# A change to a kernel

A Trainium2 kernel in Tile. Each change is traced through the code before it is run; then its result is given, and at the end why.

## The inputs

From the reference program:

~~~python
D_MODEL = 1024
BATCH = 1
SEQ = 1024
DEPTH = 1
DEC_BATCH = 8
DEC_SEQ = 8
PAST_LEN = 256
PAGE_SIZE = 128
RET_HEADS = 4
RET_DK = 128
RET_DV = 256
RET_QK = RET_HEADS * RET_DK
RET_V = RET_HEADS * RET_DV
RET_CHUNK = 128
ROPE_BASE = 10000.0
POOL_WINDOWS = (2, 4, 8, 16)
POOL_GROUPS = 4
POOL_GDIM = 128
POOL_WIDTH = POOL_GROUPS * POOL_GDIM
POOL_BUF = 15
NSA_HEADS = 8
NSA_KV_HEADS = 2
NSA_GROUP = NSA_HEADS // NSA_KV_HEADS
NSA_DH = 64
NSA_WIDTH = NSA_HEADS * NSA_DH
NSA_KV = NSA_KV_HEADS * NSA_DH
L_CMP = 32
L_SEL = 64
N_SEL = 16
WINDOW = 512
Q_BLOCK = 128
FORCE_SCORE = 1e4
N_BUCKETS = 32
MAX_DIST = 128
EPS = 1e-6
IN_SIZES = (RET_QK, RET_QK, RET_V, RET_V,
            POOL_WIDTH, POOL_WIDTH,
            NSA_WIDTH, NSA_KV, NSA_KV, NSA_KV, NSA_KV, NSA_KV, NSA_KV, 3 * NSA_HEADS, NSA_WIDTH,
            3 * D_MODEL)
D_IN = sum(IN_SIZES)
kernel_name = "hybrid_retention_pool_nsa_decoder_step"
~~~

The reference program's inputs, by name, type and shape:

~~~text
x_prompt: float32 [1, 1024, 1024]
x_sample: float32 [8, 8, 1024]
state_ret: float32 [1, 8, 4, 128, 256]
state_pool: float32 [1, 8, 15, 512]
cache_win: float32 [1, 8, 256, 2, 2, 64]
cache_cmp: float32 [1, 20, 128, 2, 2, 64]
cache_sel: float32 [1, 20, 128, 2, 2, 64]
page_table: int32 [8, 2]
norm_gain: float32 [1, 1024]
w_in: float32 [1, 1024, 8984]
w_pool: float32 [1, 4, 128, 128]
pool_scale: float32 [1, 512]
pe_cmp: float32 [1, 32, 2, 2, 64]
w_ck: float32 [1, 64, 64]
w_cv: float32 [1, 64, 64]
w_br_a: float32 [1, 1024, 1024]
w_br_b: float32 [1, 512, 1024]
w_br_c: float32 [1, 512, 1024]
w_out: float32 [1, 1024, 1024]
rel_bias: float32 [32, 8]
final_gain: float32 [1024]
~~~

## The kernel

This version passes the check below. Parts that the changes do not touch are left out, as marked.

~~~python
import math
from collections import deque
from contextlib import ExitStack
import numpy as np
import concourse.bass as bass
import concourse.tile as tile
from concourse import mybir
F32 = mybir.dt.float32
F16 = mybir.dt.float16
BF16 = mybir.dt.bfloat16
I32 = mybir.dt.int32
AF = mybir.ActivationFunctionType
ALU = mybir.AluOpType
PSUM = bass.MemoryType.PSUM
DRAM = bass.MemoryType.DRAM
P = 128
NTOK = 1088
NT = 9
NKT = 8
KSEG = ((0, 384), (384, 384), (768, 320))
N_EARLY = 2
NHL, NPT = 2, 2
LAG = 2
ND = (4,)*8
GA2 = 6
NSTAGE = 4
NEG = -1.0e30
CLAMP = -1.0e29
LOW = -3.0e38
LN_PS = math.log(1024.0)
LMIN = 1024.0e-30
WS = 64.0
IWS = 1.0 / 64.0
Y0 = 1040
NY = 2048
C_RET = 0
C_RG = 2048
C_PU = 3072
C_PG = 3584
C_NQ = 4096
C_KV = 4608
C_NG = 5400
C_MG = 5912
def _bucket(dist):
    n = np.maximum(dist, 0)
    nf = np.maximum(n, 1).astype(np.float32)
    large = 16 + (np.log(nf / np.float32(16)) / np.float32(math.log(8.0)) * np.float32(16)).astype(np.int32)
    return np.where(n < 16, n, np.minimum(large, 31))
def shape_constants():
    f32 = np.float32
    c = {}
    c["c_ident"] = np.eye(P, dtype=f32)
    a4 = np.zeros((P, 4), f32)
    a4[np.arange(P), np.arange(P) // 32] = 1.0 / 32
# ... lines 55 to 63 left out
    pos = np.concatenate([np.arange(1024), np.tile(256 + np.arange(8), 8)]).astype(f32)
# ... lines 65 to 92 left out
    c["c_pcnt"] = pc.astype(f32)
    return c
class Kern:
    def __init__(self, ctx, tc, d, stage=99):
        self.tc = tc
        self.nc = tc.nc
        self.d = d
        self.ctx = ctx
        self.stage = stage
        self.n = 0
        self.wq = tc.nc.sync
        self.post = None
    def nm(self, s):
        self.n += 1
        return f"{s}_{self.n}"
    def pool(self, es, name, bufs=1, space=None, side=None):
        kw = {"reuse_waits": "tile"}
        if space is not None:
            kw["space"] = space
        if side is not None:
            kw["side"] = side
        return es.enter_context(self.tc.tile_pool(name=name, bufs=bufs, **kw))
    def run(self):
        ctx = self.ctx
        right = ExitStack()
        self.setup(ctx)
        with ExitStack() as es:
            self.kvstore(es)
            with ExitStack() as e1:
                self.phase_kv(e1)
            rp = self.pool(right, "gate", side="right")
            self.ga = [rp.tile([P, GA2, 17, 2, 64], F16, name="ga")]
            self.gc = rp.tile([P, 4, 17, 2, 64], F16, name="gc")
            with ExitStack() as e1:
                sp = self.pool(e1, "attw", bufs=2)
                ps = self.pool(e1, "aps", bufs=1, space=PSUM)
                self.wq = self.nc.scalar
                deque(self.silu_c(sp, self.gc, C_NG, ps), 0)
                fill = self.silu_c(sp, self.ga[0], C_RG, ps)
                self.prompt_attention(sp, ps, fill)
                with self.tc.issue_after(self.after.ins):
                    deque(fill, 0)
                self.wq = self.nc.sync
        if GA2 < 8:
            self.ga.append(self.pool(right, "gate2", side="right").tile([P, 8 - GA2, 17, 2, 64], F16, name="ga2"))
        with ExitStack() as eo:
            self.smc = self.pool(eo, "smc")
            with ExitStack() as es:
                self.retention(es, self.pool(es, "rps", bufs=1, space=PSUM))
            self.gb = self.pool(right, "gbp", side="right").tile([P, 4, 17, 2, 64], F16, name="gb")
            with ExitStack() as es:
                ps = self.pool(es, "sps", bufs=1, space=PSUM)
                sp = self.pool(es, "smp", bufs=1)
                pool = self.pooling(es, ps)
                next(pool)
                self.sample_attention(sp, ps)
                next(pool, None)
        with ExitStack() as es:
            self.output(es, right)
        if self.post:
            self.post(self)
    def wsplit(self, hi, lo, raw):
        nc = self.nc
        nc.scalar.activation(hi, raw, AF.Copy, scale=WS)
        nc.vector.scalar_tensor_tensor(lo, raw, WS, hi, op0=ALU.mult, op1=ALU.subtract)
    def load_c(self, *srcs):
        nc = self.nc
        raw = self.wp.tile([P, 1024], F32, tag="raw", name=self.nm("raw"), bufs=2)
        o = 0
        for src in srcs:
            n = src.shape[0]
            self.wq.dma_start(raw[:, o:o + n].rearrange("p (k c) -> p k c", c=P),
                              src.rearrange("(k p) c -> p k c", p=P))
            o += n
        hi = self.wp.tile([P, 8, P], F16, tag="whi", name=self.nm("whi"), bufs=2)
        lo = self.wp.tile([P, 8, P], F16, tag="wlo", name=self.nm("wlo"), bufs=2)
        self.wsplit(hi.rearrange("p k c -> p (k c)"), lo.rearrange("p k c -> p (k c)"), raw)
        return hi, lo
    def load_t(self, pool, cols, tag, bufs, out=None, spare=(), between=None):
        nc = self.nc
        n = sum(x[1] for x in cols)
        hi, lo = out or [pool.tile([P, 8, n], F16, tag=tag + x, name=self.nm(tag + x), bufs=bufs) for x in "hl"]
        w = self.d["w_in"][0]
        for k in range(8):
            if between and k == 4:
                between()
            if 3 <= k < 3 + len(spare):
                raw = spare[k - 3]
            else:
                raw = self.wp.tile([P, 1024], F32, tag="raw", name=self.nm("raw"), bufs=2)
            o = 0
            for c0, m in cols:
                nc.sync.dma_start(raw[:, o:o + m], w[k * P:(k + 1) * P, c0:c0 + m])
                o += m
            self.wsplit(hi[:, k, :], lo[:, k, :], raw[:, :n])
        return hi, lo
    def proj_t(self, out, hi, lo, t, c0, n):
        nc = self.nc
        m = self.tm(t)
        if t == 8:
            return self.cols2(out, self.xh[:, :, 1024:NTOK], self.xl[:, :, 1024:NTOK], hi, lo, c0, n)
        for k in range(8):
            xh = self.xh[:, k, t * P:t * P + m]
            xl = self.xl[:, k, t * P:t * P + m]
            nc.tensor.matmul(out, xh, hi[:, k, c0:c0 + n], start=(k == 0), stop=False)
            nc.tensor.matmul(out, xh, lo[:, k, c0:c0 + n], start=False, stop=False)
            nc.tensor.matmul(out, xl, hi[:, k, c0:c0 + n], start=False, stop=(k == 7))
    def cols2(self, out, xh, xl, hi, lo, c0, n):
        nc = self.nc
        n2 = n // 2
        for k in range(8):
            for a, b, c in ((xh, hi, 0), (xh, lo, 1), (xl, hi, 2)):
                for s in range(2):
                    cs = slice(c0 + s * n2, c0 + s * n2 + n2)
                    nc.tensor.matmul(out[s * 64:s * 64 + 64, :n2], a[:, k, :], b[:, k, cs],
                                     start=(k == 0 and c == 0), stop=(k == 7 and c == 2), tile_position=(0, s * 64))
    def proj_c(self, out, hi, lo, s0, n, ks=range(8)):
        nc = self.nc
        for k in ks:
            xh = self.xh[:, k, s0:s0 + n]
            xl = self.xl[:, k, s0:s0 + n]
            nc.tensor.matmul(out, hi[:, k, :], xh, start=(k == 0), stop=False)
            nc.tensor.matmul(out, hi[:, k, :], xl, start=False, stop=False)
            nc.tensor.matmul(out, lo[:, k, :], xh, start=False, stop=(k == 7))
    def evac(self, out, c0, ps, n, m):
        nc = self.nc
        if m == P:
            nc.scalar.activation(out[:, c0:c0 + n], ps[:, :n], AF.Copy, scale=IWS)
            return
        for s in range(2):
            nc.scalar.activation(out[:64, c0 + s * (n // 2):c0 + (s + 1) * (n // 2)], ps[s * 64:s * 64 + 64, :n // 2],
                                 AF.Copy, scale=IWS)
    @staticmethod
    def tm(t):
        return 64 if t == 8 else P
    def setup(self, es):
        nc, d = self.nc, self.d
        self.cp = self.pool(es, "const")
        self.pp = self.pool(es, "persist")
        self.wp = self.pool(es, "wpipe")
        self.dr = self.pool(es, "scratch", space=DRAM)
        cp = self.cp
        self.ident = cp.tile([P, P], F32, name="ident")
        self.id16 = cp.tile([P, P], F16, name="id16")
        self.a4 = cp.tile([P, 4], F32, name="a4")
        self.half = cp.tile([P, 1], F32, name="half")
        nc.vector.memset(self.half, -0.5)
        self.xh = self.pp.tile([P, 8, NTOK], F16, name="xh")
        self.xl = self.pp.tile([P, 8, NTOK], F16, name="xl")
    def norm_tile(self, xp, ps, gain, t):
        nc, d = self.nc, self.d
        m = self.tm(t)
        x = xp.tile([P, 1024], F32, tag="x", name=self.nm("x"), bufs=2)
# ... lines 246 to 255 left out
        xs = xp.tile([P, 1024], F32, tag="xs", name=self.nm("xs"), bufs=2)
        ss = xp.tile([P, 2], F32, tag="ss", name=self.nm("ss"), bufs=2)
# ... lines 258 to 267 left out
        for q in range(2):
            tp = ps.tile([P, 4, P], F32, tag="tk", name=self.nm("tp"), bufs=2)
# ... lines 270 to 276 left out
    def rsqrt(self, out, ss, scale):
        nc = self.nc
        m = out.shape[0]
        nc.vector.tensor_scalar(out, ss, scale, 1e-6, op0=ALU.mult, op1=ALU.add)
        nc.gpsimd.tensor_tensor(out, out, self.half[:m], op=ALU.pow)
    def kvstore(self, es):
        self.ac = self.pool(es, "attc")
        ac = self.ac
        self.kst = ac.tile([P, 8, 1024], F16, name="kst")
        self.qst = ac.tile([P, 8, 1024], F16, name="qst")
        self.vst = ac.tile([P, 8, 2, 2, 2, 64], F16, name="vst")
        self.kcst = ac.tile([P, 2, 2, 32], F16, name="kcst")
        self.vbd = ac.tile([P, 2, 2, 4, 64], F16, name="vbd")
        self.lnb = ac.tile([P, 1], F32, name="lnb")
        self.tnear = ac.tile([P, 8, 256], F32, name="tnear")
        self.tcmp = ac.tile([P, 8, 60], F32, name="tcmp")
        self.cfar = ac.tile([P, 8], F32, name="cfar")
        self.gate = ac.tile([P, 8, 24], F32, name="gate")
        self.wmask = ac.tile([P, P], BF16, name="wmask")
        self.idb = ac.tile([P, P], BF16, name="idb")
        pp = self.pp
        self.kns = pp.tile([P, 4, 64], F16, name="kns")
        self.vns = pp.tile([P, 2, 2, 64], F16, name="vns")
        self.qsts = pp.tile([P, 2, 8, 8, 8], F16, name="qsts")
        self.gates = pp.tile([P, 4, 3], F32, name="gates")
        self.pm = pp.tile([P, 2], F32, name="pm")
        self.wckd = pp.tile([P, 2, 64], F32, name="wckd")
        self.wcvd = pp.tile([P, 64], F32, name="wcvd")
        self.btab = self.dr.tile([8, NY], F32, name="btab")
    def bias_tables(self, bp, ps):
        nc, d = self.nc, self.d
        rb = bp.tile([33, 32], F32, name="rb", bufs=1)
# ... lines 309 to 311 left out
        pt = ps.tile([P, 512], F32, tag="pj", name="btp", bufs=3)
        oh = []
        for s in range(4):
            oh.append(bp.tile([33, 512], F32, tag="oh", name=self.nm("oh"), bufs=4))
# ... lines 316 to 318 left out
        bt = bp.tile([P, 512], F32, name="bt", bufs=1)
# ... lines 320 to 322 left out
        wm = bp.tile([P, P], F32, name="wm", bufs=1)
# ... lines 324 to 327 left out
        cf = bp.tile([P, 8], F32, name="cf", bufs=1)
        nc.sync.dma_start(cf, d["rel_bias"][31:32, :].broadcast_to([P, 8]))
        nc.vector.tensor_scalar(self.cfar, cf, 8.0, None, op0=ALU.mult)
        for c in range(4):
            tr = bp.tile([P, 2, 256], F32, tag="tr", name=self.nm("tr"), bufs=1)
# ... lines 333 to 336 left out
        tcr = bp.tile([P, 8, 10], F32, name="tcr", bufs=1)
# ... lines 338 to 341 left out
    def cmp_weights(self, bp, ps):
        nc, d = self.nc, self.d
        pe = bp.tile([32, 256], F32, name="pe", bufs=1)
        nc.sync.dma_start(pe, d["pe_cmp"][0].rearrange("l a g d -> l (a g d)"))
        pt = ps.tile([P, 2], F32, tag="cm", name="pmps")
        for a in range(2):
            nc.tensor.matmul(pt[:, a:a + 1], pe[:, a * P:(a + 1) * P], self.a4[:32, 0:1], start=True, stop=True)
        nc.vector.tensor_copy(self.pm, pt)
        for g in range(2):
            for r in range(2):
                nc.sync.dma_start(self.wckd[g * 64:(g + 1) * 64, r, :], d["w_ck"][0])
            nc.sync.dma_start(self.wcvd[g * 64:(g + 1) * 64, :], d["w_cv"][0])
    def bt_ap(self, off, ap):
        b = self.btab[:, :]
        return bass.AP(tensor=b.tensor, offset=b.offset + off, ap=ap)
    def phase_kv(self, es):
# ... lines 358 to 362 left out
        gain = kp.tile([P, 1024], F32, name="gain", bufs=1)
        self.norm_tile(kp, ps, gain, 0)
        nq = [wk.tile([P, 8, 512], F16, name="nq" + x) for x in "hl"]
        spare = [x.rearrange("p k c -> p (k c)").bitcast(F32)[:, o:o + 1024] for x in nq for o in (0, 1024)]
        kh, kl = self.load_t(wk, [(C_KV, 792)], "kv", 1, spare=spare, between=lambda: self.norm_tile(kp, ps, gain, 1))
        cmt = kp.tile([P, 2, 32], F32, name="cmt", bufs=1)
# ... lines 369 to 383 left out
    def cmp_prompt(self, kp, ps, cmt):
        nc = self.nc
        nc.vector.memset(self.vbd, 0.0)
        cmr = kp.tile([P, 4, 32], F32, name="cmr", bufs=1)
        nc.vector.tensor_copy(cmr, cmt[:, 1:2, :].to_broadcast([P, 4, 32]))
        for g in range(2):
            gr = slice(g * 64, g * 64 + 64)
            kc = ps.tile([P, 32], F32, tag="kc", name=self.nm("kc"), bufs=2)
# ... lines 392 to 394 left out
            vc = ps.tile([P, 64], F32, tag="kc", name=self.nm("vc"), bufs=2)
# ... lines 396 to 400 left out
    def kv_tile(self, kp, bp, ps, kh, kl, cmt, t):
        nc, od = self.nc, self.d
        m = self.tm(t)
        kvz = kp.tile([P, 792], F32, tag="kvz", name=self.nm("kvz"), bufs=2)
        pa = ps.tile([P, 512], F32, tag="pj", name=self.nm("pj"), bufs=3)
        self.proj_t(pa, kh, kl, t, 0, 512)
        self.evac(kvz, 0, pa, 512, m)
        pb = ps.tile([P, 512], F32, tag="pj", name=self.nm("pj"), bufs=3)
# ... lines 409 to 424 left out
        kd = kp.tile([P, 2, 2, 2, 2, 64], F16, tag="kd", name=self.nm("kd"))
        for br in range(2):
# ... lines 427 to 434 left out
        tk = ps.tile([P, 8, P], F16, tag="tk", name=self.nm("tk"), bufs=2)
# ... lines 436 to 450 left out
        else:
            for br in range(2):
                vin = kvz[:64, 384 + 256 * br:512 + 256 * br].rearrange("p (g c) -> p g c", c=64)
                vo = self.vns[br * 64:br * 64 + 64]
                vt = kp.tile([64, 2, 2, 64], F16, tag="vt", name=self.nm("vt"))
# ... lines 456 to 458 left out
        ge = kp.tile([P, 24], F32, tag="ge", name=self.nm("ge"))
        nc.scalar.activation(ge[:m], kvz[:m, 768:792], AF.Exp, scale=-1.0)
        nc.vector.tensor_scalar(ge[:m], ge[:m], 1.0, None, op0=ALU.add)
        if t < 8:
            nc.vector.reciprocal(self.gate[:, t, :], ge)
            cmps = ps.tile([P, 2, 4], F32, tag="cm", name=self.nm("cm"))
# ... lines 465 to 469 left out
        else:
            gs = kp.tile([64, 24], F32, name="gs", bufs=1)
            nc.vector.reciprocal(gs, ge[:64])
            gsd = self.dr.tile([64, 24], F32, name="gsd")
# ... lines 474 to 483 left out
    def q_tile(self, kp, ps, qh, ql, t):
# ... lines 485 to 487 left out
        pq = ps.tile([P, 512], F32, tag="pj", name=self.nm("pj"), bufs=3)
        self.proj_t(pq, qh, ql, t, 0, 512)
        qs = kp.tile([P, 8, 2, 64], F16, tag="qs", name=self.nm("qs"))
# ... lines 491 to 495 left out
        else:
            qz = kp.tile([P, 1024], F32, tag="x", name="qz", bufs=2)[:64, :512]
# ... lines 498 to 500 left out
            qt = kp.tile([P, 8, 2, 64], F16, tag="qs", name=self.nm("qs"))
            nc.vector.tensor_tensor(qt[:64, :, 0, :], qz, qs[:64, :, 0, :], op=ALU.subtract)
        tq = ps.tile([P, 8, P], F16, tag="tk", name=self.nm("tq"), bufs=2)
        for h in range(8):
            nc.tensor.transpose(tq[:, h, :m], qs[:m, h].rearrange("p a c -> p (a c)"), self.id16[:m, :m])
        if t < 8:
            nc.scalar.copy(self.qst[:, :, rows], tq)
            return
        for h in range(8):
            nc.tensor.transpose(tq[:64, h, 64:], qt[:64, h, 0], self.id16[:64, :64])
# ... lines 511 to 513 left out
    def prompt_attention(self, sp, ps, fill):
        order = range(8)
        heads = [(i, g, r) for i in order for g in range(2) for r in range(4)]
        sc, pr, out, oc = {}, {}, None, {}
        quota = 0.0
        for n in range(64 + LAG):
            if n < 64:
                sc[n] = self.head_scores(*heads[n], sp, ps)
            if n >= LAG:
                i, g, r = heads[n - LAG]
                if r == 0:
                    self.o = ps.tile([P, 2, 4, 64], F32, tag="o", name=self.nm("o"))
                s, nm, l = sc.pop(n - LAG)
                self.head_values(i, g, r, s, pr.pop(n - LAG), self.o, sp, ps)
                if r == 1 and out:
                    self.head_out(*out, sp, ps)
                if r == 3:
# ... lines 531 to 534 left out
            if n < 64:
                i = heads[n][0]
                quota += -0.12121212121212122 * (i + 1 + min(i + 1, 5)) + 3
                with self.tc.issue_after(self.after.ins):
                    while quota >= 1:
                        next(fill, None)
                        quota -= 1
                if n % 8 == 3:
                    oc[i] = self.cmp_attention(i, sp, ps)
        self.head_out(*out, sp, ps)
    @staticmethod
    def cuts(i):
        return i + 1, min(i + 1, 5), max(0, i + 1 - ND[i])
    def head_probs(self, i, r, sc, sp):
        nc = self.nc
        s, nm, l = sc
        ns, nw, np_ = self.cuts(i)
        turned = [None, None]
        for br, c0, d0, c1 in ((1, ns, ns, ns + nw), (0, 0, np_, ns)):
            c0, d0, c1 = c0 * P, d0 * P, c1 * P
            w = c1 - d0
            cast = (False)
            if w:
                hl = sp.tile([P, (10, 2 * max(ND))[br == 0] * P], F16, tag=f"hl{br}", name=self.nm("hl"), bufs=NHL)
                if not cast:
                    nc.scalar.activation(hl[:, :w], s[:, d0:c1], AF.Exp, bias=nm[:, br:br + 1], scale=0.125)
            nc.scalar.activation(s[:, c0:c1], s[:, c0:c1], AF.Exp, bias=nm[:, br:br + 1], scale=0.125,
                                 accum_out=l[:, 0, br, r:r + 1])
            if w:
                if cast:
                    nc.vector.tensor_copy(hl[:, :w], s[:, d0:c1])
                nc.gpsimd.tensor_tensor(hl[:, w:2 * w], s[:, d0:c1], hl[:, :w], op=ALU.subtract)
                t = sp.tile([P, (10, 2 * max(ND))[br == 0], P], F16, tag=f"pt{br}", name=self.nm("pt"), bufs=NPT)
                nc.sync.dma_start_transpose(t[:, :2 * w // P], hl[:, :2 * w])
                turned[br] = t
        return turned
    def head_values(self, i, g, r, s, turned, o, sp, ps):
        nc = self.nc
# ... lines 573 to 576 left out
        for b0 in range(0, np_, 4):
            n = min(4, np_ - b0)
            tp = ps.tile([P, 4, P], F32, tag="tr", name=self.nm("tp"), bufs=2)
            for b in range(n):
                nc.tensor.transpose(tp[:, b, :], s[:, (b0 + b) * P:(b0 + b + 1) * P], self.ident)
            ph = sp.tile([P, 4, P], F16, tag="ph", name=self.nm("ph"))
            pl = sp.tile([P, 4, P], F16, tag="pl", name=self.nm("pl"))
# ... lines 584 to 592 left out
    def cmp_attention(self, i, sp, ps):
        nc = self.nc
        rows = slice(i * P, i * P + P)
        s = ps.tile([P, 8, 32], F32, tag="s", name=self.nm("sc"), bufs=3)
# ... lines 597 to 600 left out
        sc = sp.tile([P, 8, 32], F32, tag="sc", name=self.nm("sc"), bufs=1)
        r0 = 28 - 4 * i
        nc.vector.tensor_tensor(sc, s, self.tcmp[:, :, r0:r0 + 32], op=ALU.add)
        st = sp.tile([P, 4, 8], F32, tag="st", name=self.nm("st"))
# ... lines 605 to 610 left out
        tp = ps.tile([P, 2, P], F32, tag="tr", name=self.nm("tp"), bufs=2)
        for g in range(2):
            nc.tensor.transpose(tp[:, g, :], sc[:, 4 * g:4 * g + 4, :].rearrange("p h c -> p (h c)"), self.ident)
        pc = sp.tile([P, 2, 2, P], F16, tag="pc", name=self.nm("pc"), bufs=1)
        nc.scalar.copy(pc[:, 0], tp)
        nc.vector.tensor_tensor(pc[:, 1], tp, pc[:, 0], op=ALU.subtract)
        o = ps.tile([P, 8, 64], F32, tag="tr", name=self.nm("oc"), bufs=2)
# ... lines 618 to 621 left out
        oc = sp.tile([P, 8, 64], F32, tag="oc", name=self.nm("oc"), bufs=1)
        nc.vector.tensor_tensor(oc, o, st[:, 3, :, None].to_broadcast([P, 8, 64]), op=ALU.mult)
        return oc
    def norm_gates(self, out, l, tmp, gate):
        nc = self.nc
        nc.vector.tensor_scalar(tmp, l, LMIN, None, op0=ALU.max)
        nc.vector.reciprocal(tmp, tmp)
        nc.vector.tensor_tensor(out, tmp, gate, op=ALU.mult)
    def head_scores(self, i, g, r, sp, ps):
# ... lines 631 to 639 left out
        s = sp.tile([P, 1664], F32, tag="S", name=self.nm("S"), bufs=3)
        st = sp.tile([P, 8], F32, tag="hst", name=self.nm("hst"), bufs=4)
        pn = ps.tile([P, 2, 256], F32, tag="s", name=self.nm("pn"), bufs=3)
        for br in range(2):
# ... lines 644 to 649 left out
        for br in range(2):
# ... lines 651 to 653 left out
        if far_w:
            pw = ps.tile([P, 512], F32, tag="s", name=self.nm("pw"), bufs=3)
# ... lines 656 to 661 left out
        for c in range(nfs):
            n = min(512, far_s - 512 * c)
            pf = ps.tile([P, 512], F32, tag="s", name=self.nm("pf"), bufs=3)
# ... lines 665 to 669 left out
        nm = sp.tile([P, 2], F32, tag="nm", name=self.nm("nm"), bufs=4)
        nc.vector.tensor_scalar(nm, st[:, 0:2], -0.125, LN_PS, op0=ALU.mult, op1=ALU.add)
        if r == 0:
            self.l = sp.tile([P, 3, 2, 4], F32, tag="l", name=self.nm("l"), bufs=4)
        return s, nm, self.l
    def far(self, out, in_, cf, m_in, m_out):
        self.nc.vector.tensor_scalar(out, in_, cf, m_in, op0=ALU.add, op1=ALU.max, accum_out=m_out)
    def head_norm(self, i, g, o, l, oc, sp):
        nc = self.nc
        gt = self.gate[:, i, 8:24].rearrange("p (b h) -> p b h", h=8)[:, :, 4 * g:4 * g + 4]
        self.norm_gates(l[:, 2], l[:, 0], l[:, 1], gt)
        ob = sp.tile([P, 2, 4, 64], F32, tag="ob", name=self.nm("ob"), bufs=1)
        f = l[:, 2].rearrange("p b h -> p (b h)")[:, :, None].to_broadcast([P, 8, 64])
        nc.vector.tensor_tensor(ob.rearrange("p b h c -> p (b h) c"), o.rearrange("p b h c -> p (b h) c"), f,
                                op=ALU.mult)
        nc.gpsimd.tensor_tensor(ob[:, 0], ob[:, 0], oc[:, 4 * g:4 * g + 4, :], op=ALU.add)
        nc.gpsimd.tensor_tensor(ob[:, 0], ob[:, 0], ob[:, 1], op=ALU.add)
        return ob
    def head_out(self, i, g, ob, sp, ps):
        nc = self.nc
        tp = ps.tile([P, 2, P], F32, tag="tr", name=self.nm("to"), bufs=2)
        for jj in range(2):
            nc.tensor.transpose(tp[:, jj, :], ob[:, 0, 2 * jj:2 * jj + 2, :].rearrange("p h c -> p (h c)"), self.ident)
        self.gated(self.gc, slice(2 * g, 2 * g + 2), slice(2 * i, 2 * i + 2), tp, sp)
    def gated(self, dst, js, cs, src, pool):
# ... lines 695 to 697 left out
        t = pool.tile([P, nj, ncs * 64], F32, tag="gtmp", name=self.nm("gtmp"))
# ... lines 699 to 711 left out
    def silu_c(self, sp, dst, c0, ps):
# ... lines 713 to 717 left out
        for j in range(nj):
# ... lines 719 to 721 left out
            for s0, n in KSEG:
                pj = ps.tile([P, 512], F32, tag="pj", name=self.nm("pj"), bufs=2)
# ... lines 724 to 727 left out
                th = sp.tile([P, 384], F32, tag="th", name=self.nm("th"), bufs=1)
# ... lines 729 to 732 left out
    def sample_prep(self, rp, ps):
        nc, d, sc = self.nc, self.d, self.smc
        ptab = rp.tile([P, 16], I32, name="ptab", bufs=1)
        pt = d["page_table"]
        nc.sync.dma_start(ptab, bass.AP(tensor=pt.tensor, offset=pt.offset, ap=[[0, P], [1, 16]]))
        idx = sc.tile([P, 16], I32, name="idx")
# ... lines 739 to 742 left out
        self.tcs = tcs = sc.tile([P, 256], F32, name="tcs")
        self.tnw = tnw = sc.tile([P, 4, 64], F32, name="tnw")
        self.tcc = tcc = sc.tile([P, 4, 64], F32, name="tcc")
        nc.vector.memset(tnw, NEG)
        nc.vector.memset(tcc, NEG)
        tr = rp.tile([P, 272], F32, name="sbr", bufs=1)
# ... lines 749 to 765 left out
        cmts = rp.tile([P, 2, 64], F32, name="cmts", bufs=1)
        raws = {}
        for c in range(18):
            if c < 16:
                raws[c] = rp.tile([P, 256], F32, tag="craw", name=self.nm("craw"), bufs=3)
                self.gather(raws[c], "cache_cmp", c)
            if c >= 2:
                raw = raws.pop(c - 2)
                cm = ps.tile([P, 2, 4], F32, tag="sa", name=self.nm("cms"), bufs=2)
# ... lines 775 to 780 left out
        self.kcs = kcs = sc.tile([P, 2, 64], F16, name="kcs")
        kch = sc.tile([P, 2, 64], F16, name="kch")
        self.vcs = vcs = sc.tile([64, 2, 2, 64], F16, name="vcs")
        for g in range(2):
            gr = slice(g * 64, g * 64 + 64)
            kc = ps.tile([P, 64], F32, tag="sa", name=self.nm("kc"), bufs=2)
# ... lines 787 to 790 left out
            vc = ps.tile([64, 64], F32, tag="sa", name=self.nm("vc"), bufs=2)
# ... lines 792 to 795 left out
    def gather(self, out, name, c):
        rows = self.d[name][0].rearrange("n p a g c -> (n p) (a g c)")
        self.nc.gpsimd.indirect_dma_start(out=out, out_offset=None, in_=rows,
                                          in_offset=bass.IndirectOffsetOnAxis(ap=self.sidx[:, c:c + 1], axis=0))
    def sample_attention(self, sp, ps):
# ... lines 801 to 804 left out
        gt = sp.tile([P, 4, 64], F32, name="sgt")
        for tt in range(4):
            raws = []
            for b in range(2):
                bb = 2 * tt + b
                raw = sp.tile([P, 2, 2, 256], F32, tag="sraw", name=self.nm("sraw"), bufs=4)
# ... lines 811 to 814 left out
            vs = sp.tile([P, 2, 2, 2, 2, 2, 64], F16, tag="svs", name=self.nm("svs"))
            ks = sp.tile([P, 2, 2, 2, 256], F16, tag="sks", name=self.nm("sks"))
            for b in range(2):
                kd = sp.tile([P, 4, 2, 2, 64], F16, tag="skd", name=self.nm("skd"))
# ... lines 819 to 823 left out
                tk = ps.tile([P, 8, P], F16, tag="sa", name=self.nm("stk"), bufs=2)
# ... lines 825 to 833 left out
            s1 = ps.tile([P, 2, 256], F32, tag="sb", name=self.nm("s1"), bufs=2)
            s2 = ps.tile([P, 3, 64], F32, tag="sb", name=self.nm("s2"), bufs=2)
# ... lines 836 to 847 left out
            s = sp.tile([P, 704], F32, tag="sS", name=self.nm("sS"))
            st = sp.tile([P, 24], F32, tag="sst", name=self.nm("sst"))
# ... lines 850 to 869 left out
            ta = ps.tile([P, 4, P], F32, tag="st", name=self.nm("ta"), bufs=1)
            for c in range(4):
                nc.tensor.transpose(ta[:, c, :], s[:, c * P:(c + 1) * P], self.ident)
            tb = ps.tile([P, 2, P], F32, tag="st", name=self.nm("tb"), bufs=1)
            nc.tensor.transpose(tb[:, 0, :], s[:, 512:640], self.ident)
            nc.tensor.transpose(tb[:64, 1, :], s[:, 640:704], self.ident)
            ph = sp.tile([P, 6, P], F16, tag="sph", name=self.nm("sph"))
            pl = sp.tile([P, 6, P], F16, tag="spl", name=self.nm("spl"))
# ... lines 878 to 882 left out
            o = ps.tile([P, 2, 64], F32, tag="sb", name=self.nm("so"), bufs=2)
# ... lines 884 to 895 left out
            oc = sp.tile([P, 2, 64], F32, tag="soc", name=self.nm("soc"))
            nc.vector.tensor_reduce(oc[:, 0, :], o.rearrange("p a c -> p c a"), axis=mybir.AxisListType.X, op=ALU.add)
            nc.vector.tensor_copy(oc[:, 1, :], oc[:, 0, :])
            to = ps.tile([P, 2, 8, 8], F32, tag="st", name=self.nm("sto"), bufs=1)
# ... lines 900 to 908 left out
    def retention(self, es, ps):
# ... lines 910 to 916 left out
        rope = rc.tile([P, 9, 2, P], F32, name="rope")
        nc.sync.dma_start(rope[:, 0:8], d["c_rope"][0:1024].rearrange("(t p) a c -> p t a c", p=P))
        nc.sync.dma_start(rope[:64, 8], d["c_rope"][1024:1088])
        mt = rc.tile([P, 4, P], F32, name="mt")
        nc.sync.dma_start(mt, d["c_mt"])
        mts = rc.tile([64, 4, 64], F32, name="mts")
        nc.sync.dma_start(mts, d["c_mts"])
        rv = rc.tile([P, 2, 2, 4], F32, name="rv")
        nc.sync.dma_start(rv, d["c_rv"])
        c2 = rc.tile([P, 2, 4], F32, name="c2")
        nc.vector.tensor_tensor(c2, rv[:, :, 0, :], rv[:, :, 0, :], op=ALU.mult)
        nc.vector.tensor_scalar(c2, c2, 1.0 / 256, None, op0=ALU.mult)
        seq = rc.tile([64, 4], F32, name="seq")
        nc.sync.dma_start(seq, d["c_seq"])
        seq16 = rc.tile([64, 4], F16, name="seq16")
        nc.vector.tensor_copy(seq16, seq)
        qm = rc.tile([P, 2, 8, 32], F16, name="qm")
        nc.vector.memset(qm, 0.0)
        am = rc.tile([64, 2, P], F16, name="amp")
# ... lines 936 to 942 left out
        for n in range(len(steps) + NSTAGE):
            z = None
            if n < len(steps):
                h, t = steps[n]
                z = ps.tile([P, 512], F32, tag="pj", name=self.nm("z"), bufs=2)
# ... lines 948 to 958 left out
    def early_gates(self, sp, ps):
        nc = self.nc
        self.egd = self.dr.tile([N_EARLY, P, NTOK], F32, name="egd")
        for e in range(N_EARLY):
            hi, lo = self.load_c(self.d["w_in"][0][:, C_MG + e * P:C_MG + (e + 1) * P])
            for s0, n in KSEG:
                pj = ps.tile([P, 512], F32, tag="pj", name=self.nm("eg"), bufs=2)
                self.proj_c(pj[:, :n], hi, lo, s0, n)
                th = sp.tile([P, 384], F32, tag="th", name=self.nm("th"), bufs=1)
                nc.scalar.activation(th[:, :n], pj[:, :n], AF.Tanh, scale=1.0 / 128)
                nc.sync.dma_start(self.egd[e, :, s0:s0 + n], th[:, :n])
    def ga_at(self, j):
        return (self.ga[0], j) if j < GA2 else (self.ga[1], j - GA2)
    def ret_tile(self, rp, ps, h, t, z, env):
# ... lines 973 to 977 left out
        rot = rp.tile([P, 2, P], F32, tag="rot", name=self.nm("rot"))
        r2 = rp.tile([P, 2, P], F32, tag="r2", name=self.nm("r2"), bufs=1)
# ... lines 980 to 985 left out
        vh = rp.tile([P, 256], F16, tag="vh", name=self.nm("vh"), bufs=3)
        vl = rp.tile([P, 256], F16, tag="vl", name=self.nm("vl"), bufs=3)
# ... lines 988 to 990 left out
        else:
            v32 = rp.tile([64, 256], F32, tag="v32", name=self.nm("v32"), bufs=1)
# ... lines 993 to 995 left out
        tp = ps.tile([P, 2, P], F32, tag="tr", name=self.nm("rtp"), bufs=2)
        for a in range(2):
            nc.tensor.transpose(tp[:, a, :m], rot[:m, a], self.ident[:m, :m])
        qh = rp.tile([P, 2, P], F16, tag="qh", name=self.nm("qh"), bufs=3)
        ql = rp.tile([P, 2, P], F16, tag="ql", name=self.nm("ql"), bufs=3)
        nc.scalar.copy(qh[:, :, :m], tp[:, :, :m])
        nc.vector.tensor_tensor(ql[:, :, :m], tp[:, :, :m], qh[:, :, :m], op=ALU.subtract)
        kh = rp.tile([P, P], F16, tag="kh", name=self.nm("kh"), bufs=3)
        kl = rp.tile([P, P], F16, tag="kl", name=self.nm("kl"), bufs=3)
# ... lines 1005 to 1009 left out
        at = ps.tile([P, P], F32, tag="sa", name=self.nm("at"), bufs=2)
        self.mm3(at[:m, :m], (qh[:, 1, :m], ql[:, 1, :m]), (qh[:, 0, :m], ql[:, 0, :m]), True, True)
        am = rp.tile([P, P], F32, tag="am", name=self.nm("am"))
        mask = mts[:, h, :] if t == 8 else mt[:, h, :]
        nc.vector.tensor_tensor(am[:m, :m], at[:m, :m], mask, op=ALU.mult)
        if t < 8:
            ah = rp.tile([P, P], F16, tag="ah", name=self.nm("ah"))
            al = rp.tile([P, P], F16, tag="al", name=self.nm("al"))
# ... lines 1018 to 1029 left out
        o = ps.tile([P, 256], F32, tag="sb", name=self.nm("ro"), bufs=2)
# ... lines 1031 to 1037 left out
        st = rp.tile([P, 4], F32, tag="rst", name=self.nm("rst"), bufs=4)
        ob = rp.tile([P, 256], F32, tag="ob", name=self.nm("ob"), bufs=3)
# ... lines 1040 to 1047 left out
    def padded(x):
        return x.rearrange("p (j x) -> p j x", x=32)[:, :, 0:16].rearrange("p j (f t) -> p j f t", t=8)
    def ret_out(self, rp, ps, h, t, ob, st):
        nc = self.nc
        nc.vector.tensor_scalar(ob, ob, st[:, 2:3], None, op0=ALU.mult)
        to = ps.tile([P, 2, P], F32, tag="tr", name=self.nm("rto"), bufs=2)
        for a in range(2):
            nc.tensor.transpose(to[:, a], ob[:, a * P:(a + 1) * P], self.ident)
        if t == 8:
            src = [self.padded(to[:, a]).rearrange("p j f t -> p f j t") for a in range(2)]
        else:
            src = to
        ga, j = self.ga_at(2 * h)
        self.gated(ga, slice(j, j + 2), slice(2 * t, 2 * t + self.tm(t) // 64), src, rp)
    def mm3(self, out, lhs, rhs, start, stop):
        nc = self.nc
        nc.tensor.matmul(out, lhs[0], rhs[0], start=start, stop=False)
        nc.tensor.matmul(out, lhs[0], rhs[1], start=False, stop=False)
        nc.tensor.matmul(out, lhs[1], rhs[0], start=False, stop=stop)
    def ret_state(self, rp, ps, h, t, state, k, v, gd):
        nc = self.nc
        pu = ps.tile([P, 256], F32, tag="sb", name=self.nm("ru"), bufs=2)
        self.mm3(pu, k, v, True, True)
        s = rp.tile([P, 256], F32, tag="S", name=self.nm("S"))
# ... lines 1072 to 1078 left out
        sh = rp.tile([P, 256], F16, tag="Sh", name=self.nm("Sh"))
        sl = rp.tile([P, 256], F16, tag="Sl", name=self.nm("Sl"))
# ... lines 1081 to 1083 left out
    def ret_load(self, rp, h, c):
        x = rp.tile([P, 2, 256], F32, tag="s0", name=self.nm("s0"), bufs=4)
        self.nc.sync.dma_start(x, self.d["state_ret"][0, 2 * c:2 * c + 2, h].rearrange("b k e -> k b e"))
        return x
    def ret_split(self, rp, x):
        xh = rp.tile([P, 2, 256], F16, tag="s0h", name=self.nm("s0h"))
        xl = rp.tile([P, 2, 256], F16, tag="s0l", name=self.nm("s0l"))
        self.nc.scalar.copy(xh, x)
        self.nc.vector.tensor_tensor(xl, x, xh, op=ALU.subtract)
        return xh, xl
    def ret_sample(self, rp, ps, h, o, qm, qh, ql, k, v, seq16, g8, states, split):
# ... lines 1095 to 1099 left out
        for f in range(2):
            r = slice(32 * f, 32 * f + 32)
            km = rp.tile([96, 4, P], F16, tag="km", name=self.nm("km"))
            vm = rp.tile([96, 256], F16, tag="vm", name=self.nm("vm"))
# ... lines 1104 to 1115 left out
            for c in range(2):
                b0 = 4 * f + 2 * c
                pu = ps.tile([P, 2, 256], F32, tag="sa", name=self.nm("su"), bufs=2)
# ... lines 1119 to 1122 left out
    def pooling(self, es, ps):
        nc, d = self.nc, self.d
        bp = self.pool(es, "plc")
        wp = self.pool(es, "plw", bufs=2)
        wpl = bp.tile([P, 4, P], F32, name="wpl")
        nc.sync.dma_start(wpl, d["w_pool"][0].rearrange("g c e -> c g e"))
        psc = bp.tile([P, 4], F32, name="psc")
# ... lines 1130 to 1132 left out
        pcnt = bp.tile([P, 4, 16], F32, name="pcnt")
        nc.sync.dma_start(pcnt, d["c_pcnt"])
        sb = bp.tile([120, 512], F32, name="sb")
        nc.sync.dma_start(sb, d["state_pool"][0].rearrange("b s c -> (b s) c"))
        op = bp.tile([15, 512], F32, name="op")
        os_ = bp.tile([120, 512], F32, name="os")
# ... lines 1139 to 1148 left out
    def pool_sums(self, g, wp, ps, pcnt, sb, op, os_):
        nc, d = self.nc, self.d
        w = 2 << g
        hi, lo = self.load_c(d["w_in"][0][:, C_PU + g * P:C_PU + g * P + P]) if g else self.wpu
        ue = wp.tile([P, 1040], F32, tag="ue", name=self.nm("ue"))
        us = wp.tile([P, 8, 23], F32, tag="us", name=self.nm("us"))
        nc.vector.memset(ue[:, 0:16], 0.0)
        for s0, n in KSEG:
            pj = ps.tile([P, 512], F32, tag="pj", name=self.nm("pj"), bufs=2)
# ... lines 1158 to 1163 left out
        tb = ps.tile([P, P], F32, tag="pl", name=self.nm("ptb"), bufs=1)
        nc.tensor.transpose(tb[:, :120], sb[:, g * P:(g + 1) * P], self.ident[:120, :120])
        nc.vector.tensor_copy(us[:, :, 0:15], tb[:, :120].rearrange("p (b s) -> p b s", s=15))
        tl = wp.tile([P, 135], F32, tag="tl", name=self.nm("tl"), bufs=1)
        nc.vector.tensor_copy(tl[:, :120].rearrange("p (b s) -> p b s", s=15), us[:, :, 8:23])
        nc.vector.tensor_copy(tl[:, 120:], ue[:, 1025:1040])
        t1 = ps.tile([P, P], F32, tag="pl", name=self.nm("pt1"), bufs=1)
        nc.tensor.transpose(t1[:120], tl[:, :120], self.ident)
        nc.vector.tensor_copy(os_[:, g * P:(g + 1) * P], t1[:120])
        t2 = ps.tile([P, P], F32, tag="pl", name=self.nm("pt2"), bufs=1)
# ... lines 1174 to 1176 left out
        while sh < w:
            nx = wp.tile([P, 1040], F32, tag="win", name=self.nm("win"))
            nxs = wp.tile([P, 8, 23], F32, tag="wins", name=self.nm("wins"))
# ... lines 1180 to 1183 left out
        dd = wp.tile([P, NTOK], F32, tag="dd", name=self.nm("dd"), bufs=2)
# ... lines 1185 to 1191 left out
    def pool_gate(self, g, wp, ps, wpl, psc, dd):
        nc, d = self.nc, self.d
        hi, lo = self.load_c(d["w_in"][0][:, C_PG + g * P:C_PG + g * P + P])
        for s0, n in KSEG:
            pj = ps.tile([P, 512], F32, tag="pj", name=self.nm("pj"), bufs=2)
            self.proj_c(pj[:, :n], hi, lo, s0, n)
            th = wp.tile([P, 384], F32, tag="th", name=self.nm("th"), bufs=1)
            nc.scalar.activation(th[:, :n], pj[:, :n], AF.Tanh, scale=1.0 / 128)
            nc.vector.scalar_tensor_tensor(th[:, :n], th[:, :n], 1.0, pj[:, :n], op0=ALU.add, op1=ALU.mult)
            y = ps.tile([P, 384], F32, tag="pl", name=self.nm("y"), bufs=1)
# ... lines 1202 to 1208 left out
    def output(self, es, right):
# ... lines 1210 to 1212 left out
        mh = mp.tile([P, 8, NTOK], F16, name="mh")
        ml = mp.tile([P, 8, NTOK], F16, name="ml")
        woh = mp.tile([P, 8, 1024], F16, name="woh")
        wol = mp.tile([P, 8, 1024], F16, name="wol")
        w = d["w_in"][0]
        with ExitStack() as e:
            wk = self.pool(e, "mwk", bufs=2)
            for j in range(8):
                cj = slice(j * P, (j + 1) * P)
                acc = [wk.tile([P, 384], F32, tag=f"acc{s}", name=self.nm("acc"), bufs=1) for s in range(3)]
                wb = None
                for br in range(3):
                    early = br == 0 and j < N_EARLY
                    if not early:
                        gh, gl = self.load_c(w[:, C_MG + br * 1024 + j * P:C_MG + br * 1024 + (j + 1) * P])
# ... lines 1228 to 1235 left out
                    for si, (s0, n) in enumerate(KSEG):
                        sg = wk.tile([P, 384], F32, tag="sg", name=self.nm("sg"))
                        if early:
                            nc.sync.dma_start(sg[:, :n], self.egd[j, :, s0:s0 + n])
                        else:
                            pg = ps.tile([P, 512], F32, tag="pg", name=self.nm("pg"), bufs=4)
                            self.proj_c(pg[:, :n], gh, gl, s0, n)
                            nc.scalar.activation(sg[:, :n], pg[:, :n], AF.Tanh, scale=1.0 / 128)
                        pb = ps.tile([P, 512], F32, tag="pb", name=self.nm("pb"), bufs=4)
                        cs = slice(s0 // 64, (s0 + n) // 64)
                        for q, k in enumerate(ks):
                            a, e = src(q)
                            bh, bl = a[:, e, cs, 0, :], a[:, e, cs, 1, :]
                            nc.tensor.matmul(pb[:, :n], wb[0][:, k], bh, start=(q == 0), stop=False)
                            nc.tensor.matmul(pb[:, :n], wb[0][:, k], bl, start=False, stop=False)
                            nc.tensor.matmul(pb[:, :n], wb[1][:, k], bh, start=False, stop=(q == len(ks) - 1))
                        dst = acc[si] if br == 0 else sg
                        nc.vector.scalar_tensor_tensor(dst[:, :n], sg[:, :n], 1.0, pb[:, :n],
# ... lines 1254 to 1256 left out
                        if br == 2:
                            nc.scalar.activation(mh[:, j, s0:s0 + n], acc[si][:, :n], AF.Copy, scale=1.0 / 128)
                            nc.vector.scalar_tensor_tensor(ml[:, j, s0:s0 + n], acc[si][:, :n], 1.0 / 128,
                                                           mh[:, j, s0:s0 + n], op0=ALU.mult, op1=ALU.subtract)
        right.close()
        for k in range(8):
            raw = self.wp.tile([P, 1024], F32, tag="raw", name=self.nm("raw"), bufs=2)
            nc.sync.dma_start(raw, d["w_out"][0][k * P:(k + 1) * P, :])
            self.wsplit(woh[:, k], wol[:, k], raw)
        yp = self.pool(es, "yp", bufs=2)
        gain = yp.tile([P, 1024], F32, name="fgain", bufs=1)
# ... lines 1268 to 1271 left out
        for t in (0, 1, 2, 3, 4, 5, 6, 8, 7):
            m = self.tm(t)
            rows = slice(t * P, t * P + P)
            x = yp.tile([P, 1024], F32, tag="x", name=self.nm("x2"))
            nc.sync.dma_start(x[:m], xsamp if t == 8 else d["x_prompt"][0, rows, :])
            y = yp.tile([P, 1024], F32, tag="y", name=self.nm("y"))
            st = yp.tile([P, 6], F32, tag="yst", name=self.nm("yst"))
            cuts = ((0, 512), (512, 320), (832, 192)) if t == 7 else ((0, 512), (512, 512))
            for q, (c0, n) in enumerate(cuts):
                cq = slice(c0, c0 + n)
                py = ps.tile([P, 512], F32, tag="pg", name=self.nm("py"), bufs=4)
                if t == 8:
                    self.cols2(py, mh[:, :, 1024:], ml[:, :, 1024:], woh, wol, c0, n)
                    y8 = yp.tile([64, 512], F32, tag="y8", name=self.nm("y8"), bufs=1)
                    self.evac(y8, 0, py, n, m)
                    nc.vector.tensor_tensor(x[:m, cq], x[:m, cq], y8, op=ALU.add)
                else:
                    for k in range(8):
                        a, b = mh[:, k, rows], ml[:, k, rows]
                        nc.tensor.matmul(py[:, :n], a, woh[:, k, cq], start=(k == 0), stop=False)
                        nc.tensor.matmul(py[:, :n], a, wol[:, k, cq], start=False, stop=False)
                        nc.tensor.matmul(py[:, :n], b, woh[:, k, cq], start=False, stop=(k == 7))
                    nc.vector.scalar_tensor_tensor(x[:, cq], py[:, :n], IWS, x[:, cq], op0=ALU.mult, op1=ALU.add)
                nc.scalar.activation(y[:m, cq], x[:m, cq], AF.Square, accum_out=st[:m, q:q + 1])
# ... lines 1296 to 1302 left out
            for q in range(2):
                cq = slice(q * 512, q * 512 + 512)
                if t == 7 and q:
                    nc.scalar.activation(y[:, cq], x[:, cq], AF.Copy, scale=r)
                else:
# ... lines 1308 to 1310 left out
OUTS = [
# ... lines 1312 to 1318 left out
INS = ["x_prompt", "x_sample", "state_ret", "state_pool", "cache_win", "cache_cmp", "cache_sel", "page_table",
       "norm_gain", "w_in", "w_pool", "pool_scale", "pe_cmp", "w_ck", "w_cv", "w_br_a", "w_br_b", "w_br_c",
       "w_out", "rel_bias", "final_gain"]
def kernel(**inputs):
# ... lines 1323 to 1327 left out
    d = {k: nc.dram_tensor(k, a.shape, mybir.dt.from_np(a.dtype), kind="ExternalInput").ap()
         for k, a in arrays.items()}
    for name, shape in OUTS:
        d[name] = nc.dram_tensor(name, shape, F32, kind="ExternalOutput").ap()
# ... lines 1332 to 1337 left out
~~~

## The check

Each version is built for the chip and then run in the instruction-level simulator with its race detector on. The run must end, and the outputs must be finite and agree with the reference within bounds. A version can fail by a data race, a semaphore race, a deadlock, NaN or inf, wrong values, a read of memory that it has not written, or a refusal by the build. The simulator fills memory that was never written with NaN and refuses most reads of bytes that still belong to an earlier tile. Tile gives a tile its slot at its first write; tiles of one tag take their slots in the order in which the code first writes them, while other ready work may be reordered; a deadlock over slots is found when the kernel is built.

## Change 1, to the kernel above

~~~diff
--- before.py
+++ after.py
@@ -101,6 +101,7 @@
         self.stage = stage
         self.n = 0
         self.wq = tc.nc.sync
+        self.wn, self.wp3 = {}, None
         self.post = None
     def nm(self, s):
         self.n += 1
@@ -133,6 +134,7 @@
                 with self.tc.issue_after(self.after.ins):
                     deque(fill, 0)
                 self.wq = self.nc.sync
+        self.wp3 = self.pool(right, "wpipe3", side="right")
         if GA2 < 8:
             self.ga.append(self.pool(right, "gate2", side="right").tile([P, 8 - GA2, 17, 2, 64], F16, name="ga2"))
         with ExitStack() as eo:
@@ -151,21 +153,26 @@
             self.output(es, right)
         if self.post:
             self.post(self)
+    def wtile(self, shape, dtype, tag):
+        n = self.wn[tag] = self.wn.get(tag, -1) + 1
+        if self.wp3 and n % 3 == 2:
+            return self.wp3.tile(shape, dtype, tag=tag, name=self.nm(tag), bufs=1)
+        return self.wp.tile(shape, dtype, tag=tag, name=self.nm(tag), bufs=2)
     def wsplit(self, hi, lo, raw):
         nc = self.nc
         nc.scalar.activation(hi, raw, AF.Copy, scale=WS)
         nc.vector.scalar_tensor_tensor(lo, raw, WS, hi, op0=ALU.mult, op1=ALU.subtract)
     def load_c(self, *srcs):
         nc = self.nc
-        raw = self.wp.tile([P, 1024], F32, tag="raw", name=self.nm("raw"), bufs=2)
+        raw = self.wtile([P, 1024], F32, "raw")
         o = 0
         for src in srcs:
             n = src.shape[0]
             self.wq.dma_start(raw[:, o:o + n].rearrange("p (k c) -> p k c", c=P),
                               src.rearrange("(k p) c -> p k c", p=P))
             o += n
-        hi = self.wp.tile([P, 8, P], F16, tag="whi", name=self.nm("whi"), bufs=2)
-        lo = self.wp.tile([P, 8, P], F16, tag="wlo", name=self.nm("wlo"), bufs=2)
+        hi = self.wtile([P, 8, P], F16, "whi")
+        lo = self.wtile([P, 8, P], F16, "wlo")
         self.wsplit(hi.rearrange("p k c -> p (k c)"), lo.rearrange("p k c -> p (k c)"), raw)
         return hi, lo
     def load_t(self, pool, cols, tag, bufs, out=None, spare=(), between=None):
@@ -179,7 +186,7 @@
             if 3 <= k < 3 + len(spare):
                 raw = spare[k - 3]
             else:
-                raw = self.wp.tile([P, 1024], F32, tag="raw", name=self.nm("raw"), bufs=2)
+                raw = self.wtile([P, 1024], F32, "raw")
             o = 0
             for c0, m in cols:
                 nc.sync.dma_start(raw[:, o:o + m], w[k * P:(k + 1) * P, c0:c0 + m])
@@ -534,7 +541,7 @@
                 pr[n - 1] = self.head_probs(i, r, sc[n - 1], sp)
             if n < 64:
                 i = heads[n][0]
-                quota += -0.12121212121212122 * (i + 1 + min(i + 1, 5)) + 3
+                quota += -0.09090909090909091 * (i + 1 + min(i + 1, 5)) + 3
                 with self.tc.issue_after(self.after.ins):
                     while quota >= 1:
                         next(fill, None)
@@ -553,7 +560,7 @@
         for br, c0, d0, c1 in ((1, ns, ns, ns + nw), (0, 0, np_, ns)):
             c0, d0, c1 = c0 * P, d0 * P, c1 * P
             w = c1 - d0
-            cast = (False)
+            cast = (br == 1)
             if w:
                 hl = sp.tile([P, (10, 2 * max(ND))[br == 0] * P], F16, tag=f"hl{br}", name=self.nm("hl"), bufs=NHL)
                 if not cast:
@@ -1260,7 +1267,7 @@
                                                            mh[:, j, s0:s0 + n], op0=ALU.mult, op1=ALU.subtract)
         right.close()
         for k in range(8):
-            raw = self.wp.tile([P, 1024], F32, tag="raw", name=self.nm("raw"), bufs=2)
+            raw = self.wtile([P, 1024], F32, "raw")
             nc.sync.dma_start(raw, d["w_out"][0][k * P:(k + 1) * P, :])
             self.wsplit(woh[:, k], wol[:, k], raw)
         yp = self.pool(es, "yp", bufs=2)
~~~

### Trace

1. Hunks in order.
- `__init__`: adds the dict `self.wn` and `self.wp3 = None`.
- `run`: opens the pool `wpipe3` on the `right` ExitStack, side right, after the attention pools close and before `gate2`.
- `wtile`: new helper. It counts requests per tag and sends each n with n % 3 == 2 to `wp3` (bufs=1) once that pool exists. All others go to `wp` (bufs=2).
- `load_c`: `raw`, `whi` and `wlo` go through `wtile`.
- `load_t`: `raw` goes through `wtile`.
- `prompt_attention`: the quota coefficient goes from -0.1212 to -0.0909.
- `head_probs`: `cast` becomes `br == 1`, so the f16 `hl1` is written by a VectorE copy.
- `output`: `raw` for `w_out`, after `right.close()`, goes through `wtile`.

2. `__init__` and the first phases. Until `run` reaches `self.wp3 = self.pool(...)`, `self.wp3` is None and the test `if self.wp3 and n % 3 == 2` is false. `wtile` then returns `self.wp.tile(..., bufs=2)` with the same shapes (raw 4096 B, whi 2048 B, wlo 2048 B) and the tag passed explicitly. `load_t` during phase_kv and the `silu_c` weights therefore take the same two slots as before. Closed by that `if`.

3. Slot rotation once `wp3` exists. Can two live tiles meet in one slot, or block each other? Take three consecutive counts of a tag: 6, 7, 8. Counts 6 and 7 go to the two `wp` slots and 8 to the single `wp3` slot; 9 and 10 take `wp`, and 11 takes `wp3`. Any three consecutive requests hold at most two `wp` slots and one `wp3` slot. The old scheme allowed two live tiles, so this one blocks less as long as the tiles are released in the order of the requests. At the switch the previous two tiles may both sit in `wp`, and the next request waits for a `wp` slot as it did before, or takes `wp3`. `self.wpu` is loaded in a part left out. Three slots likely leave more room than two for what it holds in hi and lo. No cycle is visible.

4. Stack order of the pools. The right stack is gate, wpipe3, gate2, gbp, all entered on one ExitStack, so it unwinds in reverse. `attw` and `aps` close with `e1` before `wpipe3` opens. The order is sound.

5. Space. `wp3` holds 4096 + 2048 + 2048 = 8192 B per partition. At that point gate holds `ga` at 6·17·2·64·2 = 26112 B plus `gc` at 17408 B. The retention pools have left-out allocations, so a total cannot be formed. This remains a secondary risk only.

6. Quota. For i = 0 the added amount is 3 - 0.0909·2 = 2.82 per head (before: 2.76). For i = 3 it is 3 - 0.0909·8 = 2.27 (before: 2.03). For i = 7 it is 3 - 0.0909·13 = 1.82 (before: 1.42). More `next(fill, None)` calls come early, and an exhausted generator returns None. The remainder still drains at `deque(fill, 0)`. Could an item of `fill` be lost or doubled? No, because one generator is consumed in order. The `pj` tag in `silu_c` has its own two slots, separate from `s`, `tr` and `o`. Only the interleaving moves, and no value depends on it.

7. `cast` for br = 1. The tuple is `(1, ns, ns, ns + nw)`, so c0 = d0 = ns·128 and w = nw·128. For i = 0, ns = 1 and nw = 1, giving columns 128..256. For i = 7, ns = 8 and nw = 5, giving 1024..1664, which matches `s` at 1664 columns. With `cast` true the first activation is skipped. `nc.scalar.activation(s[:, c0:c1], ...)` overwrites the scores with exp in fp32, and then `nc.vector.tensor_copy(hl[:, :w], s[:, d0:c1])` rounds to f16. Does the copy read raw scores? No: it is issued after the activation on an overlapping range, and Tile orders that read after the write. `hl[:, :w]` is written before the GpSimd subtract reads it. Both operands are in SBUF, as GpSimd needs.

8. Range and precision of that copy. Previously f16 was written by ScalarE from the same exp with the same bias `nm`; now fp32 exp is rounded by VectorE. The low part `s - hl` takes up the difference. For br = 0, `cast` is False and the path is unchanged: f16 activation first, then the in-place exp. The wide transpose `dma_start_transpose(t[:, :2 * w // P], hl[:, :2 * w])` reads the same bytes. Values agree.

9. `load_c` consumers under `wp3`. In `retention`, `pooling` and the br loop of `output`, `right` is still open, so `wp3` tiles come from an open pool. In the br loop, `gh` and `gl` are read by `proj_c` from whichever pool supplied them, and Tile tracks each tile. Nothing fails here.

10. The `w_out` loop. The printed order is `right.close()`, then `for k in range(8): raw = self.wtile([P, 1024], F32, "raw")`. `right` is the ExitStack on which `wp3` was entered, so `right.close()` exits the `wpipe3` context. Is `self.wp3` cleared in between? The diff assigns `self.wp3` only twice: None in `__init__` and the pool in `run`. No reset lies between the close and the loop. `self.wp3` is still the exited pool object, so the test stays true.

11. Running that loop. Eight consecutive counts n, n+1, ..., n+7 of tag `raw` must contain two or three with n % 3 == 2, whatever n is on entry. If n ≡ 0, k = 2 and k = 5 hit; if n ≡ 1, k = 1, 4 and 7; if n ≡ 2, k = 0, 3 and 6. Each calls `self.wp3.tile(..., tag="raw", bufs=1)` on a pool whose context has ended and whose bytes have been returned to the right side. Before the change this line used `self.wp`, which is entered on `ctx` and still open. The request is certain on every schedule and falls while the kernel is being built.

12. What can follow from it. The Trainium skill does not say what a closed pool does when asked for a tile. The likely form is a refusal while building, since the pool no longer owns space. Were the builder to accept it, the region lies near 212992 - 43520 - 8192 = 161280 B. The printed left-side tiles (persist about 39 KiB, wpipe 16 KiB, mh and ml 34 KiB, woh and wol 32 KiB, then `yp`) appear to end below that, so a numeric clash is not evident. That is what keeps a pass possible.

13. Weighing. The cast, quota and rotation changes close on printed lines. The one certain misuse is allocating `raw` from `wpipe3` after `right.close()`, met at the latest at k = 2. The unformed space sum of step 5 points to the same class. The forecast is that the build refuses the kernel.

Verdict before the run: the build refuses it (chance of passing: 23 in 100).

### Result

The version was refused by the build.

~~~text
AssertionError: assertion failed: !self.released
  line 1341, in kernel: Kern(ctx, tc, d).run()
  line 153, in run: self.output(es, right)
  line 1270, in output: raw = self.wtile([P, 1024], F32, "raw")
  line 159, in wtile: return self.wp3.tile(shape, dtype, tag=tag, name=self.nm(tag), bufs=1)
~~~

## Trying a fix

Steps 10 and 11 found this fault. The assertion `!self.released` is the closed `wpipe3`: line 1270 in `output` requests `raw`, and line 159 in `wtile` passes it to `self.wp3.tile`. The repair drops that reference when `right.close()` ends the pool.

~~~diff
--- before.py
+++ after.py
@@ -1267,4 +1267,5 @@
                                                            mh[:, j, s0:s0 + n], op0=ALU.mult, op1=ALU.subtract)
         right.close()
+        self.wp3 = None
         for k in range(8):
             raw = self.wtile([P, 1024], F32, "raw")
~~~

With `self.wp3` set to None, all eight `raw` requests of the `w_out` loop take the two slots of the open pool `wp`, as before the change. The rotation stays in force while `wpipe3` lives. What remains is space: 8192 B more beside tightly packed pools, some of them in left-out lines, and any fault of the cast or quota that the refusal hid. The printed tiles of `output` appear to fit, so a pass is likely. Chance of passing: 83 in 100.

The patched version passed the check.

The pass confirms that the build accepts the version and that space, cast and quota hold together in the simulator; no hunk was tested alone, and the patched version was not run on a chip. The patch cures the fault for the check and adds no order. It gives up the third `raw` slot in the `w_out` loop only. Requesting `raw` from `self.wp` there, as before the change, would also mend it.

## Why change 1 failed

A pool may hand out tiles only while the stack it was entered on is open; a Python reference to it outlives that stack and is still true in `if self.wp3 and n % 3 == 2`. The rule comes from the message, the order of events from the code. Before the change the `w_out` loop asked `self.wp`, which `setup(ctx)` enters on `ctx`, a stack that `right.close()` does not touch.

On a chip. The build refuses this version, so no program exists and nothing reaches a chip.

The trace in hindsight. The forecast was right. Steps 10 and 11 decided it, and both hold: no reset of `self.wp3` after `right.close()`, and two or three hits among eight counts, correctly counted for each residue. The result settles step 12's doubt about what a closed pool does: it asserts.

Step 12's address and its "appear to end below" were estimates, and steps 3 and 5 rested partly on left-out lines. Step 12's "about 39 KiB" for persist is slightly too high: the printed tiles of that pool sum to 38712 B per partition, just under 38 KiB, and nothing in the forecast turned on it. The patched version's pass closes the space doubt of step 5 for the build, so the space sum was no support for the forecast, although step 13 counted it as such.

To carry over. When a change routes an existing allocation to a new pool, check for every caller that the stack holding that pool is still open at the call, and, where a later call can still reach a stored reference used as an "is it open" test, that it is cleared when the stack is closed or that the call does not consult it.
